# A change to a kernel

A Trainium2 kernel in Tile for eight cores. Each change is traced through the code before it is run; then its result is given, and at the end why.

## The inputs

From the reference program:

~~~python
D_MODEL = 1024
BATCH = 1
SEQ = 1024
DEPTH = 1
N_MIXERS = 2
N_CONV_LAYERS = (DEPTH + N_MIXERS - 1) // N_MIXERS
N_ATTN_LAYERS = DEPTH // N_MIXERS
CONV_KERNEL = 31
CONV_EXPAND = 2
HEAD_DIM = 128
HEADS_PER_GROUP = D_MODEL // HEAD_DIM
DILATED_GROUPS = ((128, 1), (512, 4), (2048, 16))
N_GROUPS = len(DILATED_GROUPS)
N_TOTAL_HEADS = N_GROUPS * HEADS_PER_GROUP
GROUP_WIDTH = HEADS_PER_GROUP * HEAD_DIM
QKV_WIDTH = N_GROUPS * 3 * GROUP_WIDTH
BLOCK = 128
ALIBI_MAX = 8.0
D_FF = 2816
FFN_KERNEL = 3
EPS = 1e-6
kernel_name = "hybrid_conformer_dilated_attn_convffn"
_drawn_inputs = setup_float32
def setup_float32(seed: int = 0) -> dict:
    key = jax.random.key(0)
    ks = jax.random.split(key, 24)
    f32 = jnp.float32
    nrm = lambda k, shape, scale: jax.random.normal(k, shape, f32) * scale
    D, Lc, La = D_MODEL, N_CONV_LAYERS, N_ATTN_LAYERS
    return {
        "x": jax.random.normal(ks[0], (BATCH, SEQ, D), f32),
        "norm_mix": 1.0 + nrm(ks[1], (DEPTH, D), 0.02),
        "norm_ffn": 1.0 + nrm(ks[2], (DEPTH, D), 0.02),
        "cm_w_in": nrm(ks[3], (Lc, D, CONV_EXPAND * D), D ** -0.5),
        "cm_b_in": nrm(ks[4], (Lc, CONV_EXPAND * D), 0.02),
        "cm_dw": nrm(ks[5], (Lc, CONV_KERNEL, D), CONV_KERNEL ** -0.5),
        "cm_dw_b": nrm(ks[6], (Lc, D), 0.02),
        "cm_ln_g": 1.0 + nrm(ks[7], (Lc, D), 0.02),
        "cm_ln_b": nrm(ks[8], (Lc, D), 0.02),
        "cm_w_out": nrm(ks[9], (Lc, D, D), D ** -0.5),
        "cm_b_out": nrm(ks[10], (Lc, D), 0.02),
        "at_w_qkv": nrm(ks[11], (La, D, QKV_WIDTH), D ** -0.5),
        "at_q_norm": 1.0 + nrm(ks[12], (La, N_TOTAL_HEADS, HEAD_DIM), 0.02),
        "at_k_norm": 1.0 + nrm(ks[13], (La, N_TOTAL_HEADS, HEAD_DIM), 0.02),
        "at_w_out": nrm(ks[14], (La, GROUP_WIDTH, D), GROUP_WIDTH ** -0.5),
        "ff_w_up": nrm(ks[15], (DEPTH, D, 2 * D_FF), D ** -0.5),
        "ff_dw": nrm(ks[16], (DEPTH, FFN_KERNEL, 2 * D_FF), FFN_KERNEL ** -0.5),
        "ff_dw_b": nrm(ks[17], (DEPTH, 2 * D_FF), 0.02),
        "ff_w_down": nrm(ks[18], (DEPTH, D_FF, D), D_FF ** -0.5),
    }
def setup_float32(seed=0):
    import zlib
    import numpy as np
    out = dict(_drawn_inputs(seed))
    spreads = {}
    factors = {'norm_mix': 4.163,
     'norm_ffn': 4.129,
     'cm_b_in': 4.276,
     'cm_ln_g': 4.179,
     'cm_ln_b': 5.058,
     'cm_b_out': 3.004,
     'ff_dw_b': 4.381,
     'cm_dw_b': 5.21}
    for name, (base, spread) in spreads.items():
        noise = np.random.default_rng([zlib.crc32(name.encode()), seed]).standard_normal(out[name].shape)
        drawn = base * np.exp(spread * noise) if base else spread * noise
        out[name] = __import__('jax').numpy.asarray(drawn.astype(out[name].dtype))
    for name, factor in factors.items():
        out[name] = (out[name] * factor).astype(out[name].dtype)
    return out
def setup_inputs():
    return {k: jnp.asarray(v).astype(jnp.bfloat16) for k, v in setup_float32(0).items()}
~~~

## The kernel

This version passes the check below.

~~~python
from contextlib import ExitStack
import ml_dtypes
import numpy as np
from concourse import bass, mybir
from concourse.libnrt import PhysicalAddress
from concourse.replica_groups import get_dma_mask_from_physical, logical_to_physical_core_id
BF = mybir.dt.bfloat16
F32 = mybir.dt.float32
AF = mybir.ActivationFunctionType
ALU = mybir.AluOpType
ET = mybir.EngineType
EPS = 1e-6
D = 1024
WARM = (5, 0, 3, 0, 1, 4, 2)
NB = 11
SYNC = mybir.DependencyInfo(mybir.DependencyClass.Sync, mybir.DependencyReason.DATA)
def input_shard_spec():
    return {
        "x": (None, ("core_a", "core_b"), None),
        "cm_dw": (None, None, "hbm"),
        "cm_dw_b": (None, "hbm"),
    }
def kernel(tc, ins, outs):
    nc = tc.nc
    x = ins["x"][0]
    out = outs[0][0]
    w_in = ins["cm_w_in"][0].rearrange("(k p) f -> p k f", p=128)
    w_out = ins["cm_w_out"][0].rearrange("(k p) f -> p k f", p=128)
    w_up = ins["ff_w_up"][0].rearrange("(k p) f -> p k f", p=128)
    w_down = ins["ff_w_down"][0].rearrange("(k p) f -> p k f", p=128)
    si = np.tile(np.eye(32), (4, 1))
    odd = (np.arange(128) // 32 % 2)[:, None]
    cst_np = np.concatenate([si, si * (1 - odd), si * odd], axis=1).astype(ml_dtypes.bfloat16)
    cst_d = nc.inline_tensor(cst_np, name="cst")
    with ExitStack() as es:
        sb = es.enter_context(tc.sbuf_pool(name="sb", bufs=1))
        pp = es.enter_context(tc.psum_pool(name="pp", bufs=4))
        early = tc.sbuf_pool(name="early", bufs=1)
        se = early.__enter__()
        late = []
        def T(shape, dt, name):
            pool = sb
            if name in ("X2", "AA", "HF", "LN", "LZ", "Y", "gj"):
                pool = late[0]
            elif name in ("WI", "HT", "DG", "SG", "PT4", "junk", "junk2", "DWR", "DWT", "RB", "GL0", "GL1", "GL2", "GL3"):
                pool = se
            return pool.tile(shape, dt, name=name)
        def PA(dt=F32, n=512):
            return pp.tile([128, n], dt, name="pa", tag="A")
        def PB(dt=F32, n=512):
            return pp.tile([128, n], dt, name="pb", tag="B")
        U = T([128, 4, 296], BF, "U")
        UT = T([128, 8, 128], BF, "UT")
        B2 = T([128, 2, 8, 128], BF, "B2")
        HO, HP = B2[:, 0, :, :], B2[:, 1, :, :]
        HQ = T([128, 8, 260], BF, "HQ")
        HALO = T([128, 8, 2], BF, "HALO")
        A2 = T([128, NB, 128], BF, "A2")
        G = T([128, 4, 8, 256], BF, "G")
        es.enter_context(tc.manual_schedule(engines={ET.PE, ET.DVE, ET.Activation, ET.Pool, ET.SP}))
        h = nc.sync.partition_id() % 2
        X = T([128, 2, D], BF, "X")
        for s in range(2):
            nc.scalar.dma_start(out=X[:, s, :], in_=x[s * 128:(s + 1) * 128, :])
        cst = T([128, 96], BF, "cst_sb")
        SI = cst[:, 0:32]
        SE = [cst[:, 32:64], cst[:, 64:96]]
        idt = T([128, 128], BF, "idt")
        ident = idt[:]
        nc.vector.memset(ident, 0.0)
        nc.gpsimd.affine_select(out=ident, in_=ident, compare_op=ALU.not_equal, fill=1.0, base=0, pattern=[[-1, 128]], channel_multiplier=1)
        PRG = T([8, 128], BF, "PRG")
        PRB = T([12, 128], BF, "PRB")
        PR = T([112, 128], BF, "PR")
        DWR = T([128, 128], BF, "DWR")
        nc.vector.memset(DWR[:], 0.0)
        nc.vector.memset(U[:, :, 288:296], 0.0)
        nc.scalar.dma_start(out=PRG[:], in_=ins["norm_mix"][0].rearrange("(k p) -> k p", p=128))
        dummy = T([128, 512], BF, "dummy")
        nc.vector.memset(dummy[:], 0.0)
        st = T([128, 8], F32, "st")
        nc.vector.memset(st[:], 1.0)
        ones = T([1, 128], BF, "ones")
        nc.vector.memset(ones[:], 1.0)
        oned = T([128, 128], BF, "oned")
        nc.vector.memset(oned[:], 1.0 / 1024)
        onef = T([128, 128], BF, "onef")
        nc.vector.memset(onef[:], 1.0)
        mhalf = T([128, 4], F32, "mhalf")
        nc.vector.memset(mhalf[:], -0.5)
        ZU = T([128, 32], BF, "ZU")
        nc.vector.memset(ZU[:], 0.0)
        HX = T([128, 8, 2], BF, "HX")
        ZH = T([128, 8, 2], BF, "ZH")
        nc.vector.memset(ZH[:], 0.0)
        vh = nc.vector.partition_id() % 2
        tj = T([128, 2], F32, "tj")
        nc.scalar.activation(tj[:, 0:1], st[:, 0:1], AF.Sigmoid)
        bi = ins["cm_b_in"][0]
        ROW = T([1, 1024], BF, "ROW")
        fdw = ins["ff_dw"][0]
        fdb = ins["ff_dw_b"][0]
        small = []
        for v in range(2):
            small.append((PRB[4 * v:4 * v + 4, :], bi[bass.ds(h * 512 + v * 1024, 512)].rearrange("(k p) -> k p", p=128)))
        small.append((PRB[8:12, :], ins["cm_dw_b"][0].rearrange("(k p) -> k p", p=128)))
        small.append((ROW[:, 0:1024], ins["cm_b_out"][0:1, :]))
        for i, nm in enumerate(("cm_ln_g", "cm_ln_b")):
            for o in range(2):
                hh = h if o == 0 else 1 - h
                small.append((PR[8 * i + 4 * o:8 * i + 4 * o + 4, :], ins[nm][0, bass.ds(hh * 512, 512)].rearrange("(k p) -> k p", p=128)))
        small.append((PR[16:24, :], ins["norm_ffn"][0].rearrange("(k p) -> k p", p=128)))
        for gv in range(2):
            for k in range(3):
                r0 = 24 + gv * 33 + k * 11
                small.append((PR[r0:r0 + 11, :], fdw[k, bass.ds(h * 1408 + gv * 2816, 1408)].rearrange("(b p) -> b p", p=128)))
            r0 = 90 + gv * 11
            small.append((PR[r0:r0 + 11, :], fdb[bass.ds(h * 1408 + gv * 2816, 1408)].rearrange("(b p) -> b p", p=128)))
        def small_loads(n):
            for _ in range(min(n, len(small))):
                dst, src = small.pop(0)
                nc.sync.dma_start(out=dst, in_=src)
        WI = T([128, 8, 2, 512], BF, "WI")
        for c in range(2):
            for gv in (1, 0):
                nc.sync.dma_start(out=WI[:, :, gv, c * 256:(c + 1) * 256], in_=w_in[:, :, bass.ds(h * 512 + gv * 1024 + c * 256, 256)])
                if c == 0 and gv == 0:
                    nc.sync.dma_start(out=DWR[0:124, :], in_=ins["cm_dw"][0].rearrange("k (b p) -> (k b) p", p=128))
                    nc.sync.dma_start(out=cst[:], in_=cst_d[:, :])
                small_loads(3 if gv == 1 and c == 0 else 1)
        hist = []
        def load(dst, src, gate=None):
            i = nc.sync.dma_start(out=dst, in_=src).ins
            if len(hist) >= 2:
                tc.add_manual_dep(i, hist[-2].name, SYNC, reason="throttle")
            if gate is not None:
                tc.add_manual_dep(i, gate.name, SYNC, reason="gate")
            hist.append(i)
        WO = T([128, 8, D], BF, "WO")
        WU = T([128, 8, 2, 1408], BF, "WU")
        WD = T([128, 22, D], BF, "WD")
        wo_pieces = []
        for o in range(2):
            for j in range(2):
                hh = h if o == 0 else 1 - h
                k0 = 4 * o + 2 * j
                wo_pieces.append((WO[:, k0:k0 + 2, :], w_out[:, bass.ds(hh * 4 + 2 * j, 2), :]))
        wu_pieces = []
        for lo, n in ((0, 256), (256, 256), (512, 256), (768, 256), (1024, 384)):
            for gv in range(2):
                wu_pieces.append((WU[:, :, gv, lo:lo + n], w_up[:, :, bass.ds(h * 1408 + gv * 2816 + lo, n)]))
        wd_pieces = []
        for c in range(4):
            for o in range(2):
                hh = h if o == 0 else 1 - h
                wd_pieces.append((WD[:, o * NB:(o + 1) * NB, c * 256:(c + 1) * 256], w_down[:, bass.ds(hh * NB, NB), c * 256:(c + 1) * 256]))
        pieces = wo_pieces + wu_pieces + wd_pieces
        for p_ in pieces[:4]:
            load(*p_)
            small_loads(4)
        def warm(n, cols=512, P=PB):
            w_ = P()
            for _ in range(n):
                nc.tensor.matmul(w_[:, 0:cols], lhsT=dummy[:, 0:128], rhs=dummy[:, 0:cols], start=True, stop=True)
        with tc.collective(
            replica_groups=[list(range(8))],
            shared_outs=[U[:], UT[:], HP, HALO[:], A2[:], G[:]],
            sems=19,
        ) as cc:
            sem_i = [0]
            def next_sem():
                sem_i[0] += 1
                return cc.sems[sem_i[0] - 1]
            def send(arm, rank, dst, src, sem, eight=False):
                base = arm.logical - arm.logical % 8
                pp_ = logical_to_physical_core_id(base + rank, arm.node_id_4)
                pa = PhysicalAddress.from_phys(pp_, node_id=arm.node_id_4)
                mask = get_dma_mask_from_physical(arm.pa.phys, pp_)
                if eight:
                    bits = [e for e in range(16) if mask >> e & 1][-8:]
                    mask = sum(1 << e for e in bits)
                    assert len(bits) == 8
                else:
                    assert mask == 0xFFFF, hex(mask)
                cc.remote_dma(dst, src, remote_sem=sem, pid=pa.pnc, routing_id=pa.rid, dma_engine_mask=mask)
            def rsqrt(dst, src, n=1):
                nc.gpsimd.tensor_tensor(out=dst, in0=src, in1=mhalf[:, 0:n], op=ALU.pow)
            warm(WARM[0])
            junk = T([128, 512], BF, "junk")
            junk2 = T([128, 512], BF, "junk2")
            r1 = T([128, 4], F32, "r1")
            vv = T([128, 4], F32, "vv")
            dg = [T([128, 128], BF, f"dg{s}") for s in range(2)]
            sq = T([128, 4], F32, "sq")
            def sumsq(s):
                nc.scalar.activation(junk[:], X[:, s, 512:1024], AF.Square, scale=1 / 32.0, accum_out=sq[:, 2 * s:2 * s + 1])
                nc.vector.scalar_tensor_tensor(out=junk2[:], in0=X[:, s, 0:512], scalar=1 / 1024.0, in1=X[:, s, 0:512], op0=ALU.mult, op1=ALU.mult, accum_out=sq[:, 2 * s + 1:2 * s + 2])
            def var(s):
                nc.vector.scalar_tensor_tensor(out=vv[:, s:s + 1], in0=sq[:, 2 * s + 1:2 * s + 2], scalar=EPS, in1=sq[:, 2 * s:2 * s + 1], op0=ALU.add, op1=ALU.add)
            ptp = PB(BF, 1024)
            nc.tensor.transpose(ptp[:, 0:8], PRG[:], ident[0:8, 0:8])
            pt = [PA() for _ in range(4)]
            for s in range(2):
                sumsq(s)
                var(s)
                for k in range(8):
                    o = (k % 2) * 256 + s * 128
                    nc.tensor.matmul(pt[k // 2][:, o:o + 128], lhsT=X[:, s, k * 128:(k + 1) * 128], rhs=ident, start=True, stop=True)
            ptd = PB(BF, 1024)
            nc.tensor.transpose(ptd[:, 0:128], DWR[:], ident)
            rsqrt(r1[:, 0:2], vv[:, 0:2], 2)
            warm(WARM[6])
            PC0 = T([128, 20], F32, "PC0")
            nc.vector.tensor_copy(PC0[:, 0:8], ptp[:, 0:8])
            DWT = T([128, 128], BF, "DWT")
            HT = T([128, 8, 256], BF, "HT")
            for k in range(8):
                src = pt[k // 2][:, (k % 2) * 256:(k % 2) * 256 + 256]
                if k in (2, 3, 6, 7):
                    nc.scalar.activation(HT[:, k, :], src, AF.Copy, scale=PC0[:, k:k + 1])
                else:
                    nc.vector.tensor_scalar(HT[:, k, :], src, PC0[:, k:k + 1], None, ALU.mult)
            nc.scalar.copy(DWT[:], ptd[:, 0:128])
            for s in range(2):
                nc.vector.tensor_scalar(dg[s][:], ident, r1[:, s:s + 1], None, ALU.mult)
            XO = T([128, D], BF, "XO")
            dwt = DWT[:].rearrange("p (c e s b) -> p c s e b", c=2, e=2, s=8)
            DG = T([128, 4, 2, 8, 2, 32], BF, "DG")
            def diag(b, cs=(0, 1)):
                for c in cs:
                    nc.gpsimd.tensor_tensor(
                        out=DG[:, b, c, :, :, :],
                        in0=dwt[:, c, :, :, b].unsqueeze(3).to_broadcast([128, 8, 2, 32]),
                        in1=SI.unsqueeze(1).unsqueeze(1).to_broadcast([128, 8, 2, 32]), op=ALU.mult)
            SG = T([128, 4, 256], BF, "SG")
            PT4 = T([128, 4, 4, 264], BF, "PT4")
            CT = T([128, 2, 4, 128], BF, "CT")
            korder = (0, 2, 1, 3, 4, 6, 5, 7)
            RB = T([128, 256], BF, "RB")
            GL = [T([128, 256], BF, f"GL{i}") for i in range(4)]
            pa_ = {}
            def mm8(b, gv, p=None, part=(0, 8)):
                p = p or PB()
                for i, k in list(enumerate(korder))[part[0]:part[1]]:
                    nc.tensor.matmul(p[:, 0:256], lhsT=WI[:, k, gv, b * 128:(b + 1) * 128], rhs=HT[:, k, :], start=(i == 0), stop=(i == 7))
                return p
            def gate_mm(b):
                pa_[b, 1] = mm8(b, 1)
            def gate(b):
                nc.vector.tensor_tensor(out=GL[b % 2][:], in0=pa_[b, 1][:, 0:256], in1=RB[:], op=ALU.mult)
                nc.scalar.activation(SG[:, b, :], GL[b % 2][:], AF.Sigmoid, bias=PC0[:, 12 + b:13 + b])
            def val(b, p=None):
                p = mm8(b, 0, p, (4, 8)) if p else mm8(b, 0)
                nc.vector.tensor_tensor(out=GL[2 + b % 2][:], in0=p[:, 0:256], in1=RB[:], op=ALU.mult)
                return nc.vector.scalar_tensor_tensor(out=U[:, b, 32:288], in0=GL[2 + b % 2][:], scalar=PC0[:, 8 + b:9 + b], in1=SG[:, b, :], op0=ALU.add, op1=ALU.mult).ins
            def halo(b):
                sem = next_sem()
                for arm in tc.SwitchCoreId([ET.Pool], n=128):
                    r = arm.logical % 8
                    src = U[:, b, 258:288] if r < 6 else ZU[:, 0:30]
                    send(arm, (r + 2) % 8, U[:, b, 2:32], src, sem, eight=True)
                return sem
            last_cs, last_pt, last_own = [None], [None], [None]
            def conv(b, sem, P):
                cc.wait_inc(sem, 8, acquire=[U[:, b, 2:32]])
                banks = [P() for _ in range(4)]
                for s in range(8):
                    for i in range(4):
                        for c in range(2):
                            k = 16 * c + s
                            nc.tensor.matmul(
                                banks[i][64 * c:64 * c + 64, 0:264],
                                lhsT=DG[32 * i:32 * i + 32, b, c, s, :, :].rearrange("p e m -> p (e m)"),
                                rhs=U[32 * i:32 * i + 32, b, k + 2:k + 266],
                                start=(s == 0), stop=(s == 7),
                                tile_position=(32 * i, 64 * c), skip_group_check=True)
                for i in range(4):
                    if i % 2 == 0:
                        nc.scalar.copy(PT4[:, b, i, :], banks[i][:, 0:264])
                    else:
                        last_pt[0] = nc.vector.tensor_copy(PT4[:, b, i, :], banks[i][:, 0:264]).ins
            def combine(b, P):
                for s in range(2):
                    c = P()
                    for e in range(2):
                        for i in range(4):
                            t0 = s * 128 + 8 * e
                            nc.tensor.matmul(c[32 * i:32 * i + 32, 0:128], lhsT=SE[e], rhs=PT4[:, b, i, t0:t0 + 128], start=(e == 0), stop=(e == 1), tile_position=(0, 32 * i), skip_group_check=True)
                    if s == 0:
                        nc.scalar.activation(CT[:, s, b, :], c[:, 0:128], AF.Identity, bias=PC0[:, 16 + b:17 + b])
                    else:
                        last_cs[0] = nc.vector.tensor_scalar(CT[:, s, b, :], c[:, 0:128], PC0[:, 16 + b:17 + b], None, ALU.add).ins
            def exchange(*parts):
                sems = [next_sem() for _ in parts]
                for arm in tc.SwitchCoreId([ET.Pool], n=128):
                    r = arm.logical % 8
                    for sem, (lo, hi) in zip(sems, parts):
                        send(arm, r ^ 1, UT[:, 4 + lo:4 + hi, :], CT[:, 1 - r % 2, lo:hi, :], sem)
                return sems
            def own(lo, hi):
                last_own[0] = nc.vector.tensor_copy(UT[:, lo:hi, :], CT[:, bass.ds(vh, 1), lo:hi, :].rearrange("p s k t -> p (s k) t")).ins
            lst = []
            def moments(lo, hi):
                for k in range(lo, hi):
                    nc.tensor.matmul(lst[1][:, 0:128], lhsT=UT[:, k, :], rhs=UT[:, k, :], start=(k == 0), stop=(k == 7), skip_group_check=True)
                    nc.tensor.matmul(lst[2][:, 128:129], lhsT=UT[:, k, :], rhs=oned[:, 0:1], start=(k == 0), stop=(k == 7), skip_group_check=True)
            diag(0, (0,))
            gate_mm(0)
            prb = PA()
            for t in range(2):
                nc.tensor.matmul(prb[:, t * 128:t * 128 + 128], lhsT=onef[:], rhs=dg[t][:], start=True, stop=True)
            nc.vector.tensor_copy(RB[:], prb[:, 0:256])
            ptb = PA(BF, 1024)
            nc.tensor.transpose(ptb[:, 0:12], PRB[:], ident[0:12, 0:12])
            nc.vector.tensor_copy(PC0[:, 8:20], ptb[:, 0:12])
            gate(0)
            val(0)
            w0 = halo(0)
            diag(0, (1,))
            gate_mm(1)
            gate(1)
            val(1)
            w1 = halo(1)
            diag(1)
            diag(2)
            gate_mm(2)
            gate(2)
            p2 = mm8(2, 0, None, (0, 4))
            conv(0, w0, PA)
            load(*pieces[4], gate=val(2, p2))
            w2 = halo(2)
            diag(3)
            conv(1, w1, PA)
            combine(0, PB)
            nc.vector.tensor_copy(XO[:], X[:, bass.ds(vh, 1), :].rearrange("p s f -> p (s f)"))
            gate_mm(3)
            gate(3)
            u3 = val(3)
            load(*pieces[5], gate=u3)
            nc.scalar.activation(tj[:, 1:2], st[:, 0:1], AF.Silu)
            w3 = halo(3)
            conv(2, w2, PA)
            load(*pieces[6])
            conv(3, w3, PA)
            combine(1, PB)
            combine(2, PB)
            combine(3, PA)
            s01, s2, s3 = exchange((0, 2), (2, 3), (3, 4))
            ptp1 = PB(BF, 1024)
            nc.tensor.transpose(ptp1[:, 0:112], PR[:], ident[0:112, 0:112])
            PC1 = T([128, 112], F32, "PC1")
            nc.scalar.copy(PC1[:], ptp1[:, 0:112])
            own(0, 2)
            own(2, 4)
            lst += [PA(), PA(), PA()]
            spans = ((0, 512), (512, 256), (768, 256))
            px = [PB() for _ in spans]
            def prelude(i):
                o, n = spans[i]
                nc.tensor.matmul(px[i][:, 0:n], lhsT=ones[:], rhs=ROW[:, o:o + n], start=True, stop=False)
                nc.tensor.matmul(px[i][:, 0:n], lhsT=ident, rhs=XO[:, o:o + n], start=False, stop=False)
            prelude(0)
            warm(WARM[0 + 1])
            moments(0, 4)
            cc.wait_inc(s01, 16, acquire=[UT[:, 4:6, :]])
            moments(4, 6)
            cc.wait_inc(s2, 16, acquire=[UT[:, 6:7, :]])
            moments(6, 7)
            cc.wait_inc(s3, 16, acquire=[UT[:, 7:8, :]])
            moments(7, 8)
            for k in range(8):
                nc.tensor.matmul(lst[0][:, 0:128], lhsT=oned[:], rhs=UT[:, k, :], start=(k == 0), stop=(k == 7))
            early.__exit__(None, None, None)
            ft = es.enter_context(tc.sbuf_pool(name="ft", bufs=3))
            late.append(es.enter_context(tc.sbuf_pool(name="late", bufs=1)))
            prelude(1)
            prelude(2)
            warm(WARM[4])
            mp, qp, qm = lst
            mb = T([128, 128], BF, "mb")
            rb = T([128, 128], BF, "rb")
            dgr = T([128, 128], BF, "dgr")
            nc.scalar.copy(mb[:], mp[:, 0:128])
            gj = T([128, 128], BF, "gj")
            stat = nc.vector.tensor_scalar(vv[:, 0:1], qm[:, 128:129], -1.0, None, ALU.mult).ins
            for i_, p_ in enumerate(pieces[7:11]):
                load(*p_, gate=stat if i_ == 0 else None)
            nc.vector.tensor_scalar(vv[:, 2:3], qm[:, 128:129], vv[:, 0:1], EPS, ALU.mult, ALU.add)
            nc.vector.scalar_tensor_tensor(out=gj[:], in0=qp[:, 0:128], scalar=1 / 1024.0, in1=ident, op0=ALU.mult, op1=ALU.mult, accum_out=vv[:, 1:2])
            nc.vector.tensor_scalar(vv[:, 3:4], vv[:, 1:2], vv[:, 2:3], EPS, ALU.add, ALU.max)
            rsqrt(r1[:, 2:3], vv[:, 3:4])
            LN = T([128, 8, 128], BF, "LN")
            LZ = T([128, 8, 128], BF, "LZ")
            Y = T([128, 8, 128], BF, "Y")
            nc.vector.tensor_tensor(out=LN[:], in0=UT[:], in1=mb[:].unsqueeze(1).to_broadcast([128, 8, 128]), op=ALU.subtract)
            nc.vector.tensor_scalar(dgr[:], ident, r1[:, 2:3], None, ALU.mult)
            prb = PB()
            nc.tensor.matmul(prb[:, 0:128], lhsT=onef[:], rhs=dgr[:], start=True, stop=True)
            warm(WARM[5], P=PA)
            for k in range(2):
                nc.vector.tensor_tensor(out=LZ[:, k, :], in0=LN[:, k, :], in1=prb[:, 0:128], op=ALU.mult)
            nc.vector.tensor_copy(rb[:], prb[:, 0:128])
            for k0, k1 in ((2, 5), (5, 8)):
                nc.vector.tensor_tensor(out=LZ[:, k0:k1, :], in0=LN[:, k0:k1, :], in1=rb[:].unsqueeze(1).to_broadcast([128, k1 - k0, 128]), op=ALU.mult)
            for k in range(8):
                nc.scalar.activation(Y[:, k, :], LZ[:, k, :], AF.Silu, bias=PC1[:, 8 + k:9 + k], scale=PC1[:, k:k + 1])
            for k in range(8):
                for i in range(2):
                    o, n = spans[i]
                    nc.tensor.matmul(px[i][:, 0:n], lhsT=Y[:, k, :], rhs=WO[:, k, o:o + n], start=False, stop=(k == 7))
            for k in range(8):
                o, n = spans[2]
                nc.tensor.matmul(px[2][:, 0:n], lhsT=Y[:, k, :], rhs=WO[:, k, o:o + n], start=False, stop=(k == 7))
            HF = T([128, D], BF, "HF")
            jk = T([128, 512], BF, "jk")
            jk2 = T([128, 512], BF, "jk2")
            nc.scalar.activation(jk[:], px[0][:], AF.Square, scale=1 / 32.0, accum_out=st[:, 3:4])
            nc.vector.tensor_copy(HF[:, 512:768], px[1][:, 0:256])
            nc.vector.scalar_tensor_tensor(out=jk2[:, 0:256], in0=HF[:, 512:768], scalar=1 / 1024.0, in1=HF[:, 512:768], op0=ALU.mult, op1=ALU.mult, accum_out=st[:, 4:5])
            nc.scalar.activation(jk[:, 0:256], px[2][:, 0:256], AF.Square, scale=1 / 32.0, accum_out=st[:, 5:6])
            nc.vector.tensor_scalar(vv[:, 3:4], st[:, 4:5], st[:, 3:4], EPS, ALU.add, ALU.add)
            nc.vector.tensor_tensor(out=st[:, 6:7], in0=vv[:, 3:4], in1=st[:, 5:6], op=ALU.add)
            nc.vector.tensor_copy(HF[:, 0:512], px[0][:])
            rsqrt(r1[:, 3:4], st[:, 6:7])
            nc.scalar.copy(HF[:, 768:1024], px[2][:, 0:256])
            warm(WARM[2])
            dgf = T([128, 128], BF, "dgf")
            nc.vector.tensor_scalar(dgf[:], ident, r1[:, 3:4], None, ALU.mult)
            pf = [PA() for _ in range(4)]
            for k in range(8):
                nc.tensor.matmul(pf[k // 2][:, (k % 2) * 128:(k % 2 + 1) * 128], lhsT=HF[:, k * 128:(k + 1) * 128], rhs=dgf[:], start=True, stop=True)
            for k in range(8):
                src = pf[k // 2][:, (k % 2) * 128:(k % 2 + 1) * 128]
                if k // 2 % 2:
                    ho_last = nc.scalar.activation(HO[:, k, :], src, AF.Copy, scale=PC1[:, 16 + k:17 + k]).ins
                else:
                    nc.vector.tensor_scalar(HO[:, k, :], src, PC1[:, 16 + k:17 + k], None, ALU.mult)
            hx_i = nc.vector.tensor_copy(HX[:], HO[:, :, 126:128]).ins
            load(*pieces[11], gate=hx_i)
            for p_ in pieces[12:]:
                load(*p_)
            hs = [next_sem(), next_sem()]
            hx = next_sem()
            for arm in tc.SwitchCoreId([ET.Pool], n=128):
                r = arm.logical % 8
                for i in range(2):
                    send(arm, r ^ 1, HP[:, 4 * i:4 * i + 4, :], HO[:, 4 * i:4 * i + 4, :], hs[i])
                if r % 2 == 1:
                    src = ZH if r == 7 else HX
                    for s in range(2):
                        send(arm, (r + 1 + s) % 8, HALO[:], src[:], hx, eight=True)
            nc.vector.tensor_copy(HQ[:, :, 132:260], HO)
            cc.wait_inc(hs[0], 16, acquire=[HP[:, 0:4, :]])
            nc.vector.tensor_copy(HQ[:, 0:4, 2:130], HP[:, 0:4, :])
            cc.wait_inc(hs[1], 16, acquire=[HP[:, 4:8, :]])
            nc.vector.tensor_copy(HQ[:, 4:8, 2:130], HP[:, 4:8, :])
            nc.vector.tensor_copy(HQ[:, :, bass.ds(vh * 130, 2)], B2[:, bass.ds(vh, 1), :, 126:128].rearrange("p s k t -> p (s k) t"))
            cc.wait_inc(hx, 8, acquire=[HALO[:]])
            nc.vector.tensor_copy(HQ[:, :, bass.ds((1 - vh) * 130, 2)], HALO[:])
            X2 = T([128, D], F32, "X2")
            for p, (o, n) in zip(px, spans):
                nc.scalar.copy(X2[:, o:o + n], p[:, 0:n])
            AA = T([128, 2, NB, 128], BF, "AA")
            groups = ((0, 7), (7, 9), (9, 10), (10, 11))
            tiles = {}
            EARLY = 6
            def group(g):
                return PB() if g % 2 == 0 else PA()
            def upmm(g, p, part):
                b, gv = g // 2, g % 2
                for k in range(8):
                    lhsT = WU[:, k, gv, b * 128:(b + 1) * 128]
                    if part == "own":
                        nc.tensor.matmul(p[:, 132:260], lhsT=lhsT, rhs=HO[:, k, :], start=(k == 0), stop=(k == 7), skip_group_check=True)
                    elif part == "rest":
                        nc.tensor.matmul(p[:, 0:132], lhsT=lhsT, rhs=HQ[:, k, 0:132], start=(k == 0), stop=(k == 7), skip_group_check=True)
                    else:
                        nc.tensor.matmul(p[:, 0:260], lhsT=lhsT, rhs=HQ[:, k, :], start=(k == 0), stop=(k == 7))
            eps_ = {}
            for g in range(EARLY):
                eps_[g] = group(g)
                upmm(g, eps_[g], "own")
            warm(WARM[3])
            for g in range(EARLY):
                upmm(g, eps_[g], "rest")
            def up(b):
                ps = []
                for gv in range(2):
                    g = 2 * b + gv
                    p = eps_[g] if g in eps_ else group(g)
                    if g >= EARLY:
                        upmm(g, p, "all")
                    ps.append(p[:, 0:260].rearrange("p (s t) -> p s t", s=2))
                w = lambda gv, kk: PC1[:, 24 + gv * 33 + kk * 11 + b:25 + gv * 33 + kk * 11 + b]
                t0 = [ft.tile([128, 2, 128], F32, name=f"t0{gv}") for gv in range(2)]
                t1 = [ft.tile([128, 2, 128], F32, name=f"t1{gv}") for gv in range(2)]
                t2 = [ft.tile([128, 2, 128], BF, name=f"t2{gv}") for gv in range(2)]
                nc.scalar.activation(t0[0][:], ps[0][:, :, 2:130], AF.Identity, bias=PC1[:, 90 + b:91 + b], scale=w(0, 2))
                if b > 0:
                    gated(b - 1)
                nc.scalar.activation(t0[1][:], ps[1][:, :, 2:130], AF.Identity, bias=PC1[:, 101 + b:102 + b], scale=w(1, 2))
                for gv in range(2):
                    nc.vector.scalar_tensor_tensor(out=t1[gv][:], in0=ps[gv][:, :, 1:129], scalar=w(gv, 1), in1=t0[gv][:], op0=ALU.mult, op1=ALU.add)
                for gv in range(2):
                    nc.vector.scalar_tensor_tensor(out=t2[gv][:], in0=ps[gv][:, :, 0:128], scalar=w(gv, 0), in1=t1[gv][:], op0=ALU.mult, op1=ALU.add)
                tiles[b] = t2
                if b > 0:
                    prod(b - 1)
            def gated(b):
                sg = ft.tile([128, 2, 128], BF, name="sgate")
                nc.scalar.activation(sg[:], tiles[b][0][:], AF.Silu)
                tiles[b] = (sg, tiles[b][1])
            def prod(b):
                sg, v_ = tiles[b]
                eng = nc.gpsimd if b < 9 else nc.vector
                eng.tensor_tensor(out=AA[:, :, b, :], in0=sg[:], in1=v_[:], op=ALU.mult)
                todo = [g for g in groups if g[1] - 1 == b] if b < 9 else (groups[2:] if b == NB - 1 else [])
                if todo:
                    sems = [next_sem() for _ in todo]
                    for arm in tc.SwitchCoreId([ET.Pool], n=128):
                        r = arm.logical % 8
                        for sem, (lo, hi) in zip(sems, todo):
                            send(arm, r ^ 1, A2[:, lo:hi, :], AA[:, 0, lo:hi, :], sem)
                    for sem, (lo, hi) in zip(sems, todo):
                        cc.wait_inc(sem, 16, acquire=[A2[:, lo:hi, :]])
            for b in range(NB):
                up(b)
            gated(NB - 1)
            prod(NB - 1)
            pd = {}
            def down(c, gs):
                p = pd[c] if c in pd else pd.setdefault(c, PA())
                for lo, hi in gs:
                    for own in (1, 0):
                        for b in range(lo, hi):
                            nc.tensor.matmul(p[:, 0:256], lhsT=AA[:, 1, b, :] if own else A2[:, b, :], rhs=WD[:, (0 if own else NB) + b, c * 256:(c + 1) * 256], start=(b == 0 and own == 1), stop=(b == NB - 1 and not own))
            def finish(c):
                nc.vector.tensor_tensor(out=G[:, c, 0, :], in0=pd[c][:, 0:256], in1=X2[:, c * 256:(c + 1) * 256], op=ALU.add)
                sem = next_sem()
                sem2 = next_sem() if c == 3 else sem
                for arm in tc.SwitchCoreId([ET.Pool, ET.SP], n=128):
                    r = arm.logical % 8
                    if r > 0:
                        send(arm, 0, G[:, c, r, :], G[:, c, 0, :], sem if r < 4 else sem2, eight=True)
                    else:
                        rows = out[:, c * 256:(c + 1) * 256].rearrange("(r p) d -> p r d", p=128)
                        if c < 3:
                            cc.wait_inc(sem, 56, acquire=[G[:, c, 1:8, :]])
                            nc.sync.dma_start(out=rows, in_=G[:, c, :, :])
                        else:
                            cc.wait_inc(sem, 24, acquire=[G[:, c, 1:4, :]])
                            nc.sync.dma_start(out=rows[:, 0:4, :], in_=G[:, c, 0:4, :])
                            cc.wait_inc(sem2, 32, acquire=[G[:, c, 4:8, :]])
                            nc.sync.dma_start(out=rows[:, 4:8, :], in_=G[:, c, 4:8, :])
            down(0, groups[:-2])
            down(1, groups[:-2])
            down(0, groups[-2:])
            finish(0)
            down(1, groups[-2:])
            finish(1)
            for c in (2, 3):
                down(c, groups)
                finish(c)
~~~

## The check

Each version is built for the chip and then run in the instruction-level simulator with its race detector on. The run must end, and the outputs must be finite and agree with the reference within bounds. A version can fail by a data race, a semaphore race, a deadlock, NaN or inf, wrong values, a read of memory that it has not written, or a refusal by the build. The simulator fills memory that was never written with NaN and refuses most reads of bytes that still belong to an earlier tile. Tile gives a tile its slot at its first write; tiles of one tag take their slots in the order in which the code first writes them, while other ready work may be reordered; a deadlock over slots is found when the kernel is built.

## Change 1, to the kernel above

~~~diff
--- before.py
+++ after.py
@@ -58,10 +58,9 @@
         A2 = T([128, NB, 128], BF, "A2")
         G = T([128, 4, 8, 256], BF, "G")
         es.enter_context(tc.manual_schedule(engines={ET.PE, ET.DVE, ET.Activation, ET.Pool, ET.SP}))
-        h = nc.sync.partition_id() % 2
         X = T([128, 2, D], BF, "X")
         for s in range(2):
-            nc.scalar.dma_start(out=X[:, s, :], in_=x[s * 128:(s + 1) * 128, :])
+            nc.sync.dma_start(out=X[:, s, :], in_=x[s * 128:(s + 1) * 128, :])
         cst = T([128, 96], BF, "cst_sb")
         SI = cst[:, 0:32]
         SE = [cst[:, 32:64], cst[:, 64:96]]
@@ -76,6 +75,8 @@
         nc.vector.memset(DWR[:], 0.0)
         nc.vector.memset(U[:, :, 288:296], 0.0)
         nc.scalar.dma_start(out=PRG[:], in_=ins["norm_mix"][0].rearrange("(k p) -> k p", p=128))
+        nc.gpsimd.dma_start(out=DWR[0:124, :], in_=ins["cm_dw"][0].rearrange("k (b p) -> (k b) p", p=128))
+        nc.gpsimd.dma_start(out=cst[:], in_=cst_d[:, :])
         dummy = T([128, 512], BF, "dummy")
         nc.vector.memset(dummy[:], 0.0)
         st = T([128, 8], F32, "st")
@@ -93,9 +94,10 @@
         HX = T([128, 8, 2], BF, "HX")
         ZH = T([128, 8, 2], BF, "ZH")
         nc.vector.memset(ZH[:], 0.0)
-        vh = nc.vector.partition_id() % 2
         tj = T([128, 2], F32, "tj")
         nc.scalar.activation(tj[:, 0:1], st[:, 0:1], AF.Sigmoid)
+        h = nc.sync.partition_id() % 2
+        vh = nc.vector.partition_id() % 2
         bi = ins["cm_b_in"][0]
         ROW = T([1, 1024], BF, "ROW")
         fdw = ins["ff_dw"][0]
@@ -124,9 +126,6 @@
         for c in range(2):
             for gv in (1, 0):
                 nc.sync.dma_start(out=WI[:, :, gv, c * 256:(c + 1) * 256], in_=w_in[:, :, bass.ds(h * 512 + gv * 1024 + c * 256, 256)])
-                if c == 0 and gv == 0:
-                    nc.sync.dma_start(out=DWR[0:124, :], in_=ins["cm_dw"][0].rearrange("k (b p) -> (k b) p", p=128))
-                    nc.sync.dma_start(out=cst[:], in_=cst_d[:, :])
                 small_loads(3 if gv == 1 and c == 0 else 1)
         hist = []
         def load(dst, src, gate=None):
@@ -304,7 +303,7 @@
                 for k in range(lo, hi):
                     nc.tensor.matmul(lst[1][:, 0:128], lhsT=UT[:, k, :], rhs=UT[:, k, :], start=(k == 0), stop=(k == 7), skip_group_check=True)
                     nc.tensor.matmul(lst[2][:, 128:129], lhsT=UT[:, k, :], rhs=oned[:, 0:1], start=(k == 0), stop=(k == 7), skip_group_check=True)
-            diag(0, (0,))
+            diag(0)
             gate_mm(0)
             prb = PA()
             for t in range(2):
@@ -313,22 +312,24 @@
             ptb = PA(BF, 1024)
             nc.tensor.transpose(ptb[:, 0:12], PRB[:], ident[0:12, 0:12])
             nc.vector.tensor_copy(PC0[:, 8:20], ptb[:, 0:12])
+            pa_[1, 1] = mm8(1, 1, None, (0, 4))
             gate(0)
             val(0)
             w0 = halo(0)
-            diag(0, (1,))
-            gate_mm(1)
+            diag(1, (0,))
+            mm8(1, 1, pa_[1, 1], (4, 8))
             gate(1)
             val(1)
             w1 = halo(1)
-            diag(1)
-            diag(2)
+            diag(1, (1,))
+            diag(2, (0,))
             gate_mm(2)
             gate(2)
             p2 = mm8(2, 0, None, (0, 4))
             conv(0, w0, PA)
             load(*pieces[4], gate=val(2, p2))
             w2 = halo(2)
+            diag(2, (1,))
             diag(3)
             conv(1, w1, PA)
             combine(0, PB)
@@ -514,7 +515,7 @@
                 sg, v_ = tiles[b]
                 eng = nc.gpsimd if b < 9 else nc.vector
                 eng.tensor_tensor(out=AA[:, :, b, :], in0=sg[:], in1=v_[:], op=ALU.mult)
-                todo = [g for g in groups if g[1] - 1 == b] if b < 9 else (groups[2:] if b == NB - 1 else [])
+                todo = [g for g in groups if g[1] - 1 == b] if b < 8 else (groups[2:] if b == NB - 1 else [])
                 if todo:
                     sems = [next_sem() for _ in todo]
                     for arm in tc.SwitchCoreId([ET.Pool], n=128):
~~~

### Trace

1. Hunks in order.
 - Head: `h = nc.sync.partition_id() % 2` moves down. The two `X` loads go from `nc.scalar` to `nc.sync`.
 - Two new `nc.gpsimd.dma_start` lines fill `DWR[0:124, :]` and `cst`.
 - `h` and `vh` are now defined just before `bi`.
 - The old `DWR` and `cst` loads leave the `WI` loop on SP.
 - `diag(0, (0,))` becomes `diag(0)`.
 - The `pa_[1, 1]` product is split into parts (0, 4) and (4, 8) around block 0's gate and value. The halves of `diag` for blocks 1 and 2 are spread out. Touched: tag B, `DG`, the Pool queue.
 - In `prod`, `b < 9` becomes `b < 8` in the `todo` line only. Touched: `groups`, `A2`, `AA` sends, semaphores.

2. `h` and `vh`. Is either read before its new line? The first use of `h` is `bi[bass.ds(h * 512 + v * 1024, 512)]`, after the definition. The first use of `vh` is the `XO` copy, much later. The moved lines between them (memsets, `dummy`, `tj`) use neither. Closed.

3. `X` on the SP queue. Source and destination are unchanged bf16 `[128, 1024]` halves, a plain copy, which the Trainium skill assigns to SP or ACT alike. Readers `sumsq` and the `X[:, s, ...]` matmuls depend on the tile, and Tile makes their waits. Closed.

4. `DWR` and `cst` on Pool. Source `"k (b p) -> (k b) p"` on a `cm_dw` shard of 31 by 512 gives 124 rows of 128, matching `DWR[0:124, :]`. `nc.vector.memset(DWR[:], 0.0)` stands above the load, so write after write is tracked in that order. Rows 124 to 127 stay zero for the transpose. `cst_d` is bf16 128 by 96 and `cst` is `[128, 96]`: no cast, no transpose. Both are SBUF destinations, legal from Pool. `cst_d` is made at the head and `cst` is declared above the new line. Readers: `ptd` transposes `DWR`, `diag` reads `SI`, `combine` reads `SE`; all come later. The Trainium skill says that descriptor generation on Pool can be held while the Vector engine is in a 2-port mode; that delays and does not block for ever. Closed.

5. The split product. `pa_[1, 1] = mm8(1, 1, None, (0, 4))` issues i = 0..3 with `start` at i = 0. `mm8(1, 1, pa_[1, 1], (4, 8))` issues i = 4..7 with `stop` at i = 7. `enumerate` runs before slicing, so the indices are global. Between them lies `val(0)`, a full group. Could its first matmul clear the open group's bits? That needs the same bank. Tag B first writes in order, four slots: `warm(WARM[0])`, `ptp`, `ptd`, `warm(WARM[6])`, `gate_mm(0)`, block 1 gate, block 0 value, block 1 value, block 2 gate, `p2`. Block 1 gate and block 0 value, both live then, hold different slots, separate banks, since each PSUM slot is padded to one. Closed.

6. Slots against order. Block 1 gate can take `ptp`'s slot after `nc.vector.tensor_copy(PC0[:, 0:8], ptp[:, 0:8])`, which is earlier on the Vector engine. Block 0 value can take `ptd`'s slot, if no other is free first, after `nc.scalar.copy(DWT[:], ptd[:, 0:128])`, also earlier. Block 2 gate takes the slot of `gate_mm(0)` after `gate(0)` has read it. `p2` takes block 0 value's slot after `val(0)` has read it, which precedes. No wait points forward in an engine's own order. Tag A allocations do not move.

7. `diag` coverage. Block 0: `diag(0)`, both halves, before `conv(0, w0, PA)`. Block 1: half 0 after `halo(0)`, half 1 after `halo(1)`, before `conv(1, ...)`. Block 2: half 0 before `conv(0)`, half 1 after `halo(2)`, before `conv(2)`. Block 3: `diag(3)` as before. All eight halves are written once and read later. Could Pool block PE in a circle? `halo(2)` waits for `val(2, p2)`, whose PE work follows `conv(0)`. `conv(0)` needs `w0`, sent by Pool earlier on every core, and `DG[:, 0]`, done earlier still. `diag(2, (1,))` behind `halo(2)` is needed only by `conv(2)`. No circle.

8. The `todo` line, by hand with `groups = ((0, 7), (7, 9), (9, 10), (10, 11))` and `NB = 11`.
 - b = 0..5: no group has `g[1] - 1 == b`; empty.
 - b = 6: 7 - 1 = 6, so (0, 7) is sent and waited for.
 - b = 7: no group ends at 8; empty.
 - b = 8: (7, 9) has 9 - 1 = 8, but `b < 8` is false, and `b == NB - 1` is false. `todo` is empty.
 - b = 9: empty.
 - b = 10: `groups[2:]` is (9, 10) and (10, 11).
 Group (7, 9) is never sent. Its `cc.wait_inc` stands under the same `if todo:` and goes with it, so nothing hangs: the sender and the waiter vanish together on every core.

9. Semaphore count. Uses: four halos, three from `exchange`, `hs` two, `hx` one, groups now three rather than four, `finish` five. That is 18 of `sems=19`; the constant matched the old total of 19. `next_sem` never indexes past the end. Every core counts alike, so numbering agrees between sender and receiver. The page text does not show whether an unused semaphore is objected to; nothing in the kernel does.

10. Who reads `A2[:, 7:9, :]`? `down(0, groups[:-2])` takes groups (0, 7) and (7, 9). For the second, own = 1 reads `AA[:, 1, 7, :]` and `AA[:, 1, 8, :]`, which are written by `prod`. Then own = 0 reads `A2[:, 7, :]` and `A2[:, 8, :]` as `lhsT`. Is there another writer? `A2` appears in its declaration, in `shared_outs`, in the `send` destination, in the acquire and in `down`. No memset fills it. Only peers write it, and no peer writes 7:9.

11. Could those bytes hold something finite from an earlier tile? `A2` lives in `sb`, `bufs=1`, a single tile of its own name; the `early` and `late` pools swap elsewhere. So its bytes for blocks 7 and 8 were never written and carry the simulator's NaN fill. Is the read a race? No write exists to race with. Would Tile refuse an unwritten tile? `A2` is named in `shared_outs` and acquired for 0:7, 9:10 and 10:11, so the tile as a whole has writers; the gap is only inside it.

12. Consequence: the matmul with `lhsT=A2[:, 7, :]` accumulates NaN into `pd[0]`, and `finish(0)` adds it into `G[:, 0, 0, :]`. The same happens for all four column blocks on every core, and it would reach `out`.

13. Weighing. The early hunks close. The dropped group is certain on every schedule, with no hang or race before it. The cause is an unwritten read; the stated means by which the simulator shows it is the NaN fill, met in the down projection. The forecast is therefore NaN on the way, with the unwritten-read class as the close alternative.

Verdict before the run: it produces NaN or inf (chance of passing: 2 in 100).

### Result

The version read memory that it had not written, or went out of bounds.

~~~text
concourse.bass_interp.WorkerFailure: Worker process crashed during simulation: 2 (exit code 1)
Worker 2 raised RuntimeError: Attempt to read data for sbuf tensor A2_108 (id: 11) accessed memory that's uninitialized
~~~

## Trying a fix

Steps 8 to 11 already found this fault: the message's tensor `A2_108`, reported uninitialized by worker 2, is the printed `A2`, whose blocks 7 and 8 no peer sends once `b < 8` empties `todo` at b = 8. Step 13 named this class as the alternative. Restoring `b < 9` there sends group (7, 9).

~~~diff
--- before.py
+++ after.py
@@ -516,5 +516,5 @@
                 eng = nc.gpsimd if b < 9 else nc.vector
                 eng.tensor_tensor(out=AA[:, :, b, :], in0=sg[:], in1=v_[:], op=ALU.mult)
-                todo = [g for g in groups if g[1] - 1 == b] if b < 8 else (groups[2:] if b == NB - 1 else [])
+                todo = [g for g in groups if g[1] - 1 == b] if b < 9 else (groups[2:] if b == NB - 1 else [])
                 if todo:
                     sems = [next_sem() for _ in todo]
~~~

At b = 8 the group (7, 9) is sent and its count announced again, so every block of `A2` that `down` reads has a write and a wait. The semaphore count returns to 19, which equals `sems=19`. What remains is a fault hidden in the early hunks, such as the split product in tag B or the moved Pool loads; steps 2 to 7 hold for those, so a pass is expected. Chance of passing: 90 in 100.

The patched version passed the check.

The pass confirms that group (7, 9) was the fault and that the remaining hunks hold together in the simulator; no run tested any of them alone, and the patched version was not run on a chip. The patch cures the fault: the send, its count and the wait on `A2[:, 7:9, :]` are back. It gives up only the edit to the `todo` condition. All 19 semaphores are used again, and the code shows no other place to mend.

## Why change 1 failed

The rule, from the check and the message, is that for a plain matmul's operand, as here, no byte may be read before something has written it. Before the change the peer's send filled these blocks, and the acquire in `cc.wait_inc` made their readers wait for it. The send and its `cc.wait_inc` went together, so their removal left neither a hang nor a guard. A chip would be harmed (not run): it multiplies whatever SBUF holds, so the sums are wrong.

The trace in hindsight. The forecast was not right about how the failure shows, although its cause was. Steps 8 and 10 decided it, and they hold. Step 12 is false: "accumulates NaN into `pd[0]`"; the simulator refused the read before any value was used. Step 13 is false: "the stated means by which the simulator shows it is the NaN fill"; the check lists a read of memory not written as a failure of its own. Step 9's recount holds: 4 + 3 + 3 + 3 + 5 = 18 of 19. The first result shows that the build did not object to the spare semaphore and that the earlier hunks did not fail first. The patched version passed with those hunks in place, so they hid no second fault that the check finds.

To carry over. When a condition that selects which slices are sent is changed, evaluate it for every trip and check that each slice a later loop reads still has a sender; a send and its wait under one `if` vanish together without a hang.
